# A change to a kernel

A Trainium2 kernel in raw Bass. Each change is traced through the code before it is run; then its result is given, and at the end why.

## The inputs

From the reference program:

~~~python
D_MODEL = 1024
BATCH = 1
SEQ = 256
DEPTH = 1
ATT_HEADS = 8
ATT_HEAD_DIM = 64
ATT_WIDTH = ATT_HEADS * ATT_HEAD_DIM
MOBA_BLOCK = 256
MOBA_TOPK = 3
MOBA_QBLOCK = 16
ROPE_THETA = 10000.0
HGRN_HEADS = 4
HGRN_KEY_DIM = 128
HGRN_VAL_DIM = 128
HGRN_FDIM = HGRN_HEADS * HGRN_KEY_DIM
HGRN_VDIM = HGRN_HEADS * HGRN_VAL_DIM
HGRN_CHUNK = 64
N_EXPERTS = 32
TOP_K = 4
D_EXPERT = 1024
SWIGLU_LIMIT = 7.0
SWIGLU_ALPHA = 1.702
MOE_BLOCK = 128
RMS_EPS = 1e-6
NEG = -1e30
IN_WIDTHS = [ATT_WIDTH, ATT_WIDTH, ATT_WIDTH,
             HGRN_FDIM, HGRN_FDIM, HGRN_VDIM, HGRN_VDIM,
             D_MODEL, D_MODEL]
D_IN = sum(IN_WIDTHS)
IN_SPLITS = list(np.cumsum(IN_WIDTHS)[:-1].tolist())
kernel_name = 'hybrid_moba_hgrn2_moe_block'
_drawn_inputs = setup_inputs
def setup_inputs(seed: int = 0) -> dict:
    key = jax.random.key(seed)
    ks = jax.random.split(key, 16)
    f32 = jnp.float32
    nrm = lambda k, shape, s: jax.random.normal(k, shape, f32) * s
    return {
        'x': jax.random.normal(ks[0], (BATCH, SEQ, D_MODEL), f32),
        'norm1_w': 1.0 + nrm(ks[1], (DEPTH, D_MODEL), 0.02),
        'w_in': nrm(ks[2], (DEPTH, D_MODEL, D_IN), D_MODEL ** -0.5),
        'moba_up': nrm(ks[3], (DEPTH, ATT_WIDTH, D_MODEL), ATT_WIDTH ** -0.5),
        'hgrn_lb_logits': nrm(ks[4], (DEPTH + 1, HGRN_FDIM), 0.1),
        'hgrn_norm_w': 1.0 + nrm(ks[5], (DEPTH, HGRN_VDIM), 0.02),
        'hgrn_up': nrm(ks[6], (DEPTH, HGRN_VDIM, D_MODEL), HGRN_VDIM ** -0.5),
        'w_out': nrm(ks[7], (DEPTH, D_MODEL, D_MODEL), D_MODEL ** -0.5),
        'norm2_w': 1.0 + nrm(ks[8], (DEPTH, D_MODEL), 0.02),
        'router_w': nrm(ks[9], (DEPTH, D_MODEL, N_EXPERTS), D_MODEL ** -0.5),
        'router_b': nrm(ks[10], (DEPTH, N_EXPERTS), 0.01),
        'w_gate_up': nrm(ks[11], (DEPTH, N_EXPERTS, D_MODEL, 2 * D_EXPERT), D_MODEL ** -0.5),
        'b_gate_up': nrm(ks[12], (DEPTH, N_EXPERTS, 2 * D_EXPERT), 0.01),
        'w_down': nrm(ks[13], (DEPTH, N_EXPERTS, D_EXPERT, D_MODEL), D_EXPERT ** -0.5),
        'b_down': nrm(ks[14], (DEPTH, N_EXPERTS, D_MODEL), 0.01),
        'final_norm_w': 1.0 + nrm(ks[15], (D_MODEL,), 0.02),
    }
def setup_inputs(seed=0):
    import zlib
    import numpy as np
    out = dict(_drawn_inputs(seed))
    spreads = {}
    factors = {'hgrn_lb_logits': 3.13,
     'hgrn_norm_w': 2.697,
     'b_gate_up': 8.0,
     'b_down': 8.0,
     'final_norm_w': 2.867}
    for name, (base, spread) in spreads.items():
        noise = np.random.default_rng([zlib.crc32(name.encode()), seed]).standard_normal(out[name].shape)
        drawn = base * np.exp(spread * noise) if base else spread * noise
        out[name] = __import__('jax').numpy.asarray(drawn.astype(out[name].dtype))
    for name, factor in factors.items():
        out[name] = (out[name] * factor).astype(out[name].dtype)
    return out
~~~

## The kernel

This version passes the check below. Parts that the changes do not touch are left out, as marked.

~~~python
import concourse.bass as bass
from concourse import mybir
from contextlib import ExitStack
F32 = mybir.dt.float32
F32R = mybir.dt.float32r
I32 = mybir.dt.int32
ALU = mybir.AluOpType
ACT = mybir.ActivationFunctionType
AX = mybir.AxisListType
P = 128
T = 256
TT = T // P
D = 1024
KD = D // P
HEADS, DH = 8, 64
GH, GK = 4, 128
CHUNK = 64
E = 32
# ... lines 19 to 27 left out
CYCLE = 5
SCALE = DH ** -0.5
# ... lines 30 to 38 left out
PIECES = [(FB, 1, "dve", ("C", 0), None), (QB, 0, "dve", ("C", 1), None), (QB, 1, "dve", ("B", 1), "f0")] + \
# ... lines 40 to 42 left out
    [(what, j, "dve", ("A", j % 2), "va1" if n < 2 else GATES[n - 2][0]) for n, (_, what, j) in enumerate(GATES)] + \
# ... lines 44 to 47 left out
AT_PIECE = {(p[0], p[1]): n for n, p in enumerate(PIECES)}
# ... lines 49 to 52 left out
def bank_units():
    u = [("rows", "dve")] + [(f"xT{tt}{j}", "act" if j else "dve") for tt in range(TT) for j in range(2)]
    u += [("f0", "act"), ("f1", "act"), ("q0", "dve"), ("q1", "dve")]
    u += [("qa0", "act"), ("D", "dve"), ("qa1", "act"), ("L6", "act"), ("X", "act")]
# ... lines 57 to 75 left out
AT_UNIT = {name: n for n, (name, _) in enumerate(UNITS)}
BANK_OF = [OWN_BANK.get(name, n % BANKS) for n, (name, _) in enumerate(UNITS)]
# ... lines 78 to 82 left out
class Steps:
    def __init__(self, eng, own):
        self.eng, self.own, self.count, self.last = eng, own, {}, None
    def did(self, ins, sem=None, by=1):
        sem = self.own if sem is None else sem
        key = sem.name
        self.count[key] = self.count.get(key, 0) + by
        ins.then_inc(sem, by)
        self.last = (sem, self.count[key])
    def settle(self):
        self.eng.wait_ge(*self.last)
def hybrid_block(nc, A, out):
    ctx = ExitStack()
    with ctx:
        def sb(name, shape, dt=F32):
            return ctx.enter_context(nc.sbuf_tensor(name, shape, dt))
        def sem(name):
            return ctx.enter_context(nc.semaphore(name))
# ... lines 101 to 124 left out
        XN = sb("XN", [P, TT, D])
        M = sb("M", [P, 13 * 1024])
        S = sb("S", [P, 8, 4096])
        X = sb("X", [P, TT, D])
# ... lines 129 to 132 left out
        SMALL = sb("SMALL", [P, 640])
# ... lines 134 to 140 left out
        SF = S[:].rearrange("p s n -> p (s n)")
        wr8 = [S[:, 8 - RING + s, :].rearrange("p (k n) -> p k n", k=KD) for s in range(RING)]
        wr4 = [S[:, 8 - RING + s, :].rearrange("p (k n) -> p k n", k=4) for s in range(RING)]
# ... lines 144 to 171 left out
        FW = mpage(6)
        SELT = sb("SELT", [P, T])
        hTe = mpage(0).rearrange("p (k s) -> p k s", k=KD)
        Y = mpage(1)
        gate, up = mpage(2)[:, 0:512], mpage(2)[:, 512:1024]
        sg, act = mpage(3)[:, 0:512], mpage(3)[:, 512:1024]
        actT = [mpage(4)[:, 512 * b:512 * b + 512].rearrange("p (c s) -> p c s", c=4) for b in range(2)]
        selT = SELT[:]
# ... lines 180 to 183 left out
        slots = [S[:, s, :] for s in range(8)] + [mpage(8, 4), EXTRA[:]]
# ... lines 185 to 189 left out
        ss, rstd, eps = SMALL[:, 0:2], SMALL[:, 2:4], SMALL[:, 4:5]
# ... lines 191 to 198 left out
        ssp = SMALL[:, 111:115].rearrange("p (t n) -> p t n", t=TT)
        ssb = SMALL[:, 115:117]
# ... lines 201 to 217 left out
        PS = [ctx.enter_context(nc.psum_tensor(f"PS{b}", [P, 512], F32)) for b in range(BANKS)]
        acc = [[PS[2 * t + n] for n in range(2)] for t in range(TT)]
        gu = [PS[4], PS[5]]
        gath, multi = PS[6], PS[7]
# ... lines 222 to 227 left out
        moe_small_loaded, bias_loaded, fw_loaded = sem("moe_small_loaded"), sem("bias_loaded"), sem("fw_loaded")
# ... lines 229 to 231 left out
        act_step, dve_step, pool_step = sem("act_step"), sem("dve_step"), sem("pool_step")
# ... lines 233 to 240 left out
        dx_ready, dx_exp, mix_step = sem("dx_ready"), sem("dx_exp"), sem("mix_step")
        round_moved, fin_step = sem("round_moved"), sem("fin_step")
        smax_ready, exp_ready, prob_ready = sem("smax_ready"), sem("exp_ready"), sem("prob_ready")
        osq_ready, rms_ready, sig_ready, yb_ready, mix_ready = (
            sem(n) for n in ("osq_ready", "rms_ready", "sig_ready", "yb_ready", "mix_ready"))
        root2_ready, rstd2_ready, xn2_ready = sem("root2_ready"), sem("rstd2_ready"), sem("xn2_ready")
# ... lines 247 to 254 stand in the diff
        hT_hi_ready, hT_lo_ready = sem("hT_hi_ready"), sem("hT_lo_ready")
        mix_hi_ready, mix_lo_ready = sem("mix_hi_ready"), sem("mix_lo_ready")
# ... lines 257 to 263 stand in the diff
        gath_filled, hTe_ready = sem("gath_filled"), sem("hTe_ready")
        gu_filled, gu_drained = sem("gu_filled"), sem("gu_drained")
        gate_ready, sigm_ready, act_ready = sem("gate_ready"), sem("sigm_ready"), sem("act_ready")
        up_ready = sem("up_ready")
        actT_filled, actT_ready = sem("actT_filled"), sem("actT_ready")
        y_filled, y_ready, moe_done = sem("y_filled"), sem("y_ready"), sem("moe_done")
# ... lines 270 to 284 left out
        wdn = A["w_down"].rearrange("l e (h p c) n -> (l e) h p (c n)", p=P, c=4)
        gu_slot = [w.rearrange("p (k n) -> p k n", k=2) for w in slots]
        dn_slot = [w.rearrange("p (k n) -> p k n", k=4) for w in slots]
# ... lines 288 to 290 left out
        def slot_src(e, m):
            src = wgu[e + m // 4, m % 4] if m < 8 else wdn[e + (m - 8) // 2, m % 2]
# ... lines 293 to 300 left out
        def _(sp):
            for tt in range(TT):
                sp.dma_start(X[:, tt, :], A["x"][0, tt * P:(tt + 1) * P, :]).then_inc(x_loaded[tt], 16)
            sp.dma_start(CST[:, 0:128], A["cst"][:, 0:128]).then_inc(ident_loaded, 16)
            def load(e, j, m):
                slot = ring(j, m)[0]
                sp.dma_start(slots[slot], slot_src(e, m)).then_inc(slot_loaded[slot], 16)
            for n, what in enumerate(LOADS):
                if what == GB1:
                    load(0, 0, 9)
                if what == "mu":
                    filled(sp, "kT1")
                    load(0, 0, 0)
                if what == "wo0":
                    filled(sp, "ya1")
                    load(0, 0, 1)
                if what == "wo1":
                    sp.wait_ge(yb_ready, 1)
                    load(0, 0, 3)
                if n >= RING:
                    filled(sp, last_unit[LOADS[n - RING]])
                s = n % RING
                dst = wr4[s] if what in ("mu", "hu") else wr8[s]
                if n == 0:
                    sp.dma_start(dst[:, :, 0:256], load_src[what][:, :, 0:256]).then_inc(first_loaded, 16)
                    sp.dma_start(dst[:, :, 256:512], load_src[what][:, :, 256:512]).then_inc(w_loaded[s], 16)
                else:
                    sp.dma_start(dst, load_src[what]).then_inc(w_loaded[s], 16)
                if n == 1:
                    sp.dma_start(CST[:, 128:], A["cst"][:, 128:]).then_inc(cst_loaded, 16)
                    sp.dma_start(MSK[:], A["lmask"].rearrange("p (m t) -> p m t", t=CHUNK)).then_inc(lmask_loaded, 16)
            filled(sp, "hu3")
            load(0, 0, 5)
            sp.wait_ge(mix_ready, 1)
            load(0, 0, 8)
            filled(sp, "wo10")
            for m in (2, 6):
                load(0, 0, m)
            filled(sp, "wo11")
            for m in (4, 7):
                load(0, 0, m)
            def used(p, m):
                if m >= 8 and m % 2:
                    sp.wait_ge(y_filled, p * 2 + (m - 8) // 2 + 1)
                elif m % 4 == 3:
                    sp.wait_ge(gu_filled, (p * 2 + m // 4) * 2 + 2)
                else:
                    sp.wait_ge(weights_used, p * 8 + (m - m // 4 if m < 8 else 6 + (m - 8) // 2) + 1)
# ... lines 349 to 355 left out
            with sp.Fori(0, 2) as c:
                for j in range(1, CYCLE + 1):
                    load_pair(c * CYCLE + j, c * (2 * CYCLE) + 2 * j, j)
            for j in range(1, CYCLE):
                load_pair(2 * CYCLE + j, 4 * CYCLE + 2 * j, j)
            last = E // 2 - 1
# ... lines 362 to 370 stand in the diff
                with sp.Fori(1, ROUNDS) as r:
                    with sp.If(most > r * CAP):
                        for m in range(12):
                            if m < SLOTS:
                                n = PER_ROUND[m] * SLOTS - SLOTS + m
                                used(r * (E // 2) + (n // 12 - E // 2), n % 12)
                            else:
                                used(r * (E // 2), m - SLOTS)
                            load(0, 0, m)
# ... lines 380 to 386 stand in the diff
            sp.wait_ge(out_stored, 16 * 2 * TT)
        @block.gpsimd
        def _(pool):
            st = Steps(pool, pool_step)
            st.did(nc.gpsimd.memset(reset, 1.0))
# ... lines 392 to 395 left out
            for raw, units, done in ((qraw, "qa", q_roped), (kraw, "ka", k_roped)):
                for tt in range(TT):
# ... lines 398 to 401 left out
                    cs = rcos[:, tt, :].unsqueeze(1).to_broadcast([P, HEADS, 32])
                    sn = rsin[:, tt, :].unsqueeze(1).to_broadcast([P, HEADS, 32])
                    st.settle()
                    for f in range(2):
                        nc.gpsimd.tensor_tensor(t1[:, :, f, :], r4[:, :, f, :], cs, ALU.mult)
# ... lines 407 to 410 left out
                    st.did(nc.gpsimd.tensor_tensor(r4[:, :, 1, :], t1[:, :, 1, :], t2[:, :, 1, :], ALU.add), done)
# ... lines 412 to 415 left out
        def _(se):
            st = Steps(se, act_step)
# ... lines 418 to 422 left out
            def root(dst, src, scale):
                return nc.scalar.activation(dst, src, ACT.Sqrt, bias=eps, scale=scale)
            se.wait_ge(eps_ready, 1)
            st.did(nc.scalar.activation(ssb[:, 0:1], eps, ACT.Sqrt))
            for tt in range(TT):
                se.wait_ge(x_loaded[tt], 16)
                st.did(nc.scalar.activation(XN[:, tt, :], X[:, tt, :], ACT.Square, accum_out=ss[:, tt:tt + 1]))
                st.settle()
                st.did(root(rroot[:, tt:tt + 1], ss[:, tt:tt + 1], 1.0 / D), root_ready)
# ... lines 432 to 444 left out
            for tt in range(TT):
                filled(se, f"xT{tt}1")
                for a in range(4):
                    ins = nc.scalar.activation(HT1[:, 4 + a, P * tt:P * tt + P], bank(f"xT{tt}1")[:, P * a:P * a + P],
                                               ACT.Copy, scale=n1w[:, 4 + a:5 + a])
# ... lines 450 to 468 left out
            def decays(n):
# ... lines 470 to 474 left out
                nc.scalar.activation(d4[:, :, 0, :], d4[:, :, 0, :], ACT.Exp, scale=-1.0)
# ... lines 476 to 514 left out
            def exps(h):
                se.wait_ge(smax_ready, h + 1)
                s = SM[:, h % 4, :]
                nc.scalar.activation(s[:, 0:128], s[:, 0:128], ACT.Exp, bias=nmx[:, 2 * h:2 * h + 1], scale=SCALE,
                                     accum_out=rsum[:, 2 * h:2 * h + 1])
                st.did(nc.scalar.activation(s[:, 128:384], s[:, 128:384], ACT.Exp, bias=nmx[:, 2 * h + 1:2 * h + 2],
                                            scale=SCALE, accum_out=rsum[:, 2 * h + 1:2 * h + 2]), exp_ready)
# ... lines 522 to 530 left out
            for j in range(2):
                filled(se, f"o{j}")
                nc.scalar.activation(sq[:, 512 * j:512 * j + 512], bank(f"o{j}")[:], ACT.Square).then_inc(osq_ready, 1)
# ... lines 534 to 588 left out
            def squares(tt, n):
                c = slice(512 * n, 512 * n + 512)
                wait_drained(se, f"wo{tt}{n}")
                st.did(nc.scalar.activation(XN[:, tt, c], X[:, tt, c], ACT.Square, accum_out=ssp[:, tt, n:n + 1]))
                st.settle()
                if n == 0:
                    st.did(nc.scalar.activation(ssb[:, tt:tt + 1], ssp[:, tt, 0:1], ACT.Identity, bias=eps, scale=1.0 / D))
                else:
                    st.did(nc.scalar.activation(rroot[:, tt:tt + 1], ssp[:, tt, 1:2], ACT.Sqrt,
                                                bias=ssb[:, tt:tt + 1], scale=1.0 / D), root2_ready)
# ... lines 599 to 610 left out
            se.dma_start(FW, A["final_norm_w"].unsqueeze(0).to_broadcast([P, D])).then_inc(fw_loaded, 16)
            se.wait_ge(lgmax_ready, 1)
            for tt in range(TT):
                st.did(nc.scalar.activation(cum[:, tt, :], lg[:, tt, :], ACT.Exp, bias=nm4[:, tt:tt + 1]), lgexp_ready)
            st.settle()
            nc.scalar.copy(nm4, nm4).then_inc(y_ready, 1)
            se.wait_ge(bias_ready, 1)
            se.dma_start(DN_B, A["b_down"][0]).then_inc(moe_small_loaded, 16)
            def expert(i, b):
                for half in range(2):
                    se.wait_ge(gate_ready, 2 * i + half + 1)
                    c = slice(256 * half, 256 * half + 256)
                    nc.scalar.activation(sg[:, c], gate[:, c], ACT.Sigmoid, scale=ALPHA).then_inc(sigm_ready, 1)
            def drain_y(i, b):
                se.wait_ge(y_filled, i + 1)
                rows = slice(64 * b, 64 * b + 64)
                nc.scalar.copy(Y[rows, 0:512], multi[0:64, :])
                nc.scalar.copy(Y[rows, 512:1024], multi[64:128, :]).then_inc(y_ready, 1)
            def pair(p, last=False):
                expert(p * 2, 0)
                se.wait_ge(selT_filled, p + 1)
                nc.scalar.copy(selT, gath[:, 0:T]).then_inc(selT_drained, 1)
# ... lines 633 to 639 stand in the diff
            se.wait_ge(rounds_ready, 1)
            most = se.value_load(CMI[0:1, 0:1], min_val=0, max_val=T)
            with se.Fori(0, E // 2 - 1) as p:
                pair(p)
            pair(E // 2 - 1, last=True)
            with se.If(most > CAP):
                with se.Fori(1, ROUNDS) as r:
                    with se.If(most > r * CAP):
                        with se.Fori(0, E // 2) as p:
                            pair(r * (E // 2) + p)
            nc.scalar.activation(ssb[:, 0:1], eps, ACT.Sqrt)
# ... lines 651 to 673 stand in the diff
            v = nc.vector
            def drain(name, ins):
                st.did(ins, drained_by["dve"])
            st.did(v.memset(eps, EPS), eps_ready)
            def unit_norm(tt):
                ve.wait_ge(root_ready, tt + 1)
                st.did(v.reciprocal(rstd[:, tt:tt + 1], rroot[:, tt:tt + 1]))
                st.settle()
                st.did(v.tensor_scalar(XN[:, tt, :], X[:, tt, :], rstd[:, tt:tt + 1], None, ALU.mult), xn_ready)
# ... lines 683 to 716 left out
            for h in range(GH):
                c = slice(T * h, T * h + T)
# ... lines 719 to 723 left out
            def silu(j):
                ve.wait_ge(sgq_ready, j + 1)
                c = slice(512 * j, 512 * j + 512)
# ... lines 727 to 786 left out
            st.did(v.tensor_scalar(SMALL[:, 608:609], eps, 1.0, None, ALU.mult), qk_ready)
# ... lines 788 to 795 left out
            take_level("D", DIAG)
# ... lines 797 to 840 left out
            for j in range(2):
                wait_drained(ve, f"ms{j}")
                c = slice(512 * j, 512 * j + 512)
                st.did(v.reciprocal(rms[:, c], rms[:, c]))
            ve.wait_ge(dve_step, st.count[dve_step.name])
            for h in range(GH):
                c = slice(T * h, T * h + T)
# ... lines 848 to 864 left out
            for j in range(4):
                c = slice(512 * j, 512 * j + 512)
# ... lines 867 to 873 left out
            for j in range(4):
                c = slice(512 * j, 512 * j + 512)
# ... lines 876 to 883 left out
            st.did(v.tensor_scalar(SMALL[:, 609:610], eps, 1.0, None, ALU.mult), mix_ready)
            def residual(tt, n):
# ... lines 886 to 893 left out
            def chosen(tt):
                ve.wait_ge(root2_ready, tt + 1)
                st.did(v.reciprocal(rstd[:, tt:tt + 1], rroot[:, tt:tt + 1]), rstd2_ready)
# ... lines 897 to 899 left out
                drain(f"lg{tt}", v.scalar_tensor_tensor(out=lt, in0=bank(f"lg{tt}")[:, 0:E], scalar=rstd[:, tt:tt + 1], in1=RB,
# ... lines 901 to 917 left out
            def first_places(tt):
# ... lines 919 to 923 left out
                for f in range(2):
                    ins = v.tensor_scalar(sel[:, tt, CAP * f:CAP * f + CAP], iota[:, 0:CAP], posm[:, tt, f:f + 1],
                                          rstd[:, tt:tt + 1], ALU.is_equal, ALU.mult)
# ... lines 927 to 933 left out
            residual(0, 0)
            residual(1, 0)
            residual(0, 1)
            turned_in(0)
            chosen(0)
            residual(1, 1)
# ... lines 940 to 944 left out
            def select(e):
                for tt in range(TT):
                    for f in range(2):
                        ins = v.tensor_scalar(sel[:, tt, CAP * f:CAP * f + CAP], iota[:, 0:CAP],
                                              posm[:, tt, bass.ds(e + f, 1)], rstd[:, tt:tt + 1],
# ... lines 950 to 961 left out
            def drain_gathered(p):
                for part, src in enumerate((gath, multi if isinstance(p, int) and p == 0 else gu[0])):
                    ve.wait_ge(gath_filled, p * 2 + part + 1)
                    v.tensor_tensor(hTe[:, 4 * part:4 * part + 4, :], src[:].rearrange("p (k s) -> p k s", k=4),
                                    n2w[:, 4 * part:4 * part + 4].unsqueeze(2).to_broadcast([P, 4, P]),
                                    ALU.mult).then_inc(hTe_ready, 1)
            def activate(i, half):
                c = slice(256 * half, 256 * half + 256)
                ve.wait_ge(gu_filled, i * 2 + half + 1)
                g2 = gu[half][:].rearrange("p (n f) -> p n f", f=2)
                v.tensor_scalar(gate[:, c], g2[:, :, 0], LIMIT, None, ALU.min).then_inc(gate_ready, 1)
                v.tensor_scalar(up[:, c], g2[:, :, 1], LIMIT, -LIMIT, ALU.min, ALU.max).then_inc(gu_drained, 1)
                ve.wait_ge(gu_drained, i * 2 + half + 3)
                v.scalar_tensor_tensor(out=up[:, c], in0=up[:, c], scalar=1.0, in1=gate[:, c],
                                       op0=ALU.add, op1=ALU.mult).then_inc(up_ready, 1)
                ve.wait_ge(up_ready, i * 2 + half + 1)
                ve.wait_ge(sigm_ready, i * 2 + half + 1)
                v.tensor_tensor(act.rearrange("p (c q) -> p q c", c=4)[:, 64 * half:64 * half + 64, :],
                                up[:, c].rearrange("p (q c) -> p q c", c=4), sg[:, c].rearrange("p (q c) -> p q c", c=4),
                                ALU.mult).then_inc(act_ready, 1)
            def drain_actT(i, b):
                ve.wait_ge(actT_filled, i + 1)
                v.tensor_copy(actT[b], (gu[1] if b else multi)[:].rearrange("p (c s) -> p c s", c=4)).then_inc(actT_ready, 1)
            def pair(p, e, last=False):
                activate(p * 2, 0)
                select_weighted(e)
                if not last:
                    select(e + 2)
                activate(p * 2, 1)
                drain_actT(p * 2, 0)
                activate(p * 2 + 1, 0)
                activate(p * 2 + 1, 1)
                drain_actT(p * 2 + 1, 1)
                if not last:
                    bias_selector(e + 2)
                    drain_gathered(p + 1)
            st.did(v.tensor_copy(SMALL[:, 611:612], eps), gu_drained)
            st.did(v.tensor_copy(SMALL[:, 612:613], eps), gu_drained)
# ... lines 1000 to 1016 left out
            filled(ve, "wT")
            drain("wT", v.tensor_copy(wT, bank("wT")[0:E, 0:T]))
            st.settle()
            most = ve.value_load(CMI[0:1, 0:1], min_val=0, max_val=T)
            with ve.Fori(0, E // 2 - 1) as p:
# ... lines 1022 to 1028 stand in the diff
                        v.tensor_scalar(posm, posm, -float(CAP), None, ALU.add).then_inc(round_moved, 1)
                        bias_selector(0)
                        ve.wait_ge(round_moved, r)
                        select(0)
                        drain_gathered(r * (E // 2))
                        with ve.Fori(0, E // 2 - 1) as p:
# ... lines 1035 to 1058 stand in the diff
            n_unit = [0]
            def claim(name):
                for user in BANK_USER[name]:
                    wait_drained(pe, user)
                return bank(name)
            def begin(name):
# ... lines 1065 to 1077 left out
            def transposed(name, tt, j):
                ps = begin(name)
                for a in range(4):
                    k = 4 * j + a
                    ins = tr(ps[:, P * a:P * a + P], XN[:, tt, P * k:P * k + P], ident)
# ... lines 1083 to 1091 left out
            for tt in range(TT):
                for j in range(2):
                    wait_drained(pe, f"xT{tt}{j}")
                for a in range(2):
                    for k in range(KD):
                        ins = mm(ps[:, T * a + P * tt:T * a + P * tt + P], w[:, k, P * a:P * a + P],
# ... lines 1098 to 1102 left out
            def split_T(name, what, j, hi=hT_hi, lo=hT_lo, lo_there=(hT_lo_ready, 1), kn=KD):
# ... lines 1104 to 1107 left out
                for a in range(2):
                    for w, x in ((w_h, hi), (w_l, hi), (w_h, lo)):
# ... lines 1110 to 1113 left out
                        for k in range(kn):
                            ins = mm(ps[:, T * a:T * a + T], w[:, k, P * a:P * a + P], x[:, k, :],
                                     start=(k == 0 and w is w_h and x is hi), stop=(k == kn - 1 and x is lo))
                end(ins)
            def split(name, what, tt, hi=hT_hi, lo=hT_lo, lo_there=(hT_lo_ready, 1)):
# ... lines 1119 to 1122 left out
                rows = slice(P * tt, P * tt + P)
                pe.wait_ge(hi_ready, n + 1)
                for k in range(KD):
                    mm(ps[:].rearrange("p (j n) -> p j n", j=2), hi[:, k, rows], w_h[:, k], start=(k == 0), stop=False)
                wait_lo(what, 1)
                for k in range(KD):
                    mm(ps[:], hi[:, k, rows], w_l[:, k, :], start=False, stop=False)
                pe.wait_ge(*lo_there)
                for k in range(KD):
                    ins = mm(ps[:].rearrange("p (j n) -> p j n", j=2), lo[:, k, rows], w_h[:, k], start=False,
# ... lines 1133 to 1137 left out
            def level(name):
                if name == "D":
# ... lines 1140 to 1150 left out
                for h in range(GH):
                    if name == "X":
                        ins = mm(ps[:, P * h:P * h + P], lhs[:, h, 0:P], rhs[:, h, P:T], start=True, stop=True)
                    elif name == "L6":
                        for b in range(2):
                            c = C * (GH * b + h)
                            ins = mm(ps[0:C, c:c + C], lhs[:, h, P * b:P * b + C],
                                     rhs[:, h, P * b + C:P * b + P], start=True, stop=True)
                    else:
                        for b in range(2):
                            for o in (0, C):
                                c = slice(P * b + o, P * b + o + C)
                                ins = mm(ps[o:o + C, C * (GH * b + h):C * (GH * b + h) + C], lhs[:, h, c], rhs[:, h, c],
# ... lines 1164 to 1173 left out
            def scores(h):
                both = begin(f"sc{h}"), bank(f"sc{h + 1}")
                claim(f"sc{h + 1}")
                for c, q, k in ((0, 0, 0), (128, 1, 1), (256, 1, 0)):
                    for f, ps in enumerate(both):
                        r = slice(64 * f, 64 * f + 64)
                        ins = mm(ps[:, c:c + P], qT[r, h // 2, P * q:P * q + P], kT[r, h // 2, P * k:P * k + P],
# ... lines 1181 to 1191 left out
            def recurrent_out(j):
                ps = begin(f"o{j}")
                for a in range(2):
                    h, o = 2 * j + a, T * a
                    c = slice(P * h, P * h + P)
                    for b in range(2):
                        ins = mm(ps[:, o + P * b:o + P * b + P], ib[:, b, c],
                                 AT[:, GH * b + h].rearrange("p f t -> p (f t)"), start=True, stop=(b == 0))
                    ins = mm(ps[:, o + P:o + T], ib[:, 0, c], CT[:, h, :], start=False, stop=True)
                end(ins)
            split("qa0", QA, 0)
            level("D")
# ... lines 1204 to 1238 left out
            for j in range(2):
                ps = begin(f"ms{j}")
                pe.wait_ge(osq_ready, j + 1)
                end(mm(ps[:], ones, sq[:, 512 * j:512 * j + 512], start=True, stop=True))
# ... lines 1243 to 1246 left out
            for j in range(2):
                ps = begin(f"ya{j}")
                for a in range(2):
                    for q, k, c in ((0, 0, 0), (1, 1, 128), (1, 0, 256)):
                        for f in range(2):
                            h = 4 * j + 2 * a + f
                            ins = mm(ps[64 * f:64 * f + 64, T * a + P * q:T * a + P * q + P],
# ... lines 1254 to 1262 left out
            def mixed():
# ... lines 1264 to 1267 left out
                def high(tt, ks):
                    for k in ks:
                        mm(ps[tt][:].rearrange("p (j n) -> p j n", j=2), mix_hi[:, k, P * tt:P * tt + P], w_h[:, k],
                           start=(k == 0), stop=False)
                def rest(tt, ks):
                    for k in ks:
                        mm(ps[tt][:], mix_hi[:, k, P * tt:P * tt + P], w_l[:, k, :], start=False, stop=False)
# ... lines 1275 to 1286 left out
                for tt in range(TT):
                    for k in range(KD):
                        ins = mm(ps[tt][:].rearrange("p (j n) -> p j n", j=2), mix_lo[:, k, P * tt:P * tt + P], w_h[:, k],
# ... lines 1290 to 1292 left out
            def keep_clock(n, free_bank):
                for _ in range(n):
                    mm(free_bank[:], ident, CST[:, 0:512], start=True, stop=True)
# ... lines 1296 to 1298 left out
            def high1(ps, tt):
                pe.wait_ge(hi_ready, n + 1)
                for k in range(KD):
                    mm(ps[:].rearrange("p (j n) -> p j n", j=2), mix_hi[:, k, P * tt:P * tt + P], w1_h[:, k],
                       start=(k == 0), stop=False)
            def rest1(ps, tt):
                wait_lo("wo1", 1)
                for k in range(KD):
                    mm(ps[:], mix_hi[:, k, P * tt:P * tt + P], w1_l[:, k, :], start=False, stop=False)
            def low1(ps, tt):
                for k in range(KD):
                    ins = mm(ps[:].rearrange("p (j n) -> p j n", j=2), mix_lo[:, k, P * tt:P * tt + P], w1_h[:, k],
                             start=False, stop=(k == KD - 1))
                end(ins, f"wo{tt}1")
            def turned_x1(tt, half):
                ps = claim(f"x1T{tt}{half}")
                wait_drained(pe, f"wo{tt}{half}")
                for a in range(4):
                    c = 512 * half + P * a
                    ins = tr(ps[:, P * a:P * a + P], X[:, tt, c:c + P], ident)
                end(ins, f"x1T{tt}{half}")
            def logits(tt, half):
                ps = claim(f"lg{tt}") if half == 0 else bank(f"lg{tt}")
                wait_drained(pe, f"x1T{tt}{half}")
                for k in range(4 * half, 4 * half + 4):
                    ins = mm(ps[:, 0:E], HT[:, k, P * tt:P * tt + P], RW[:, k, :], start=(k == 0), stop=(k == KD - 1))
                if half:
                    end(ins, f"lg{tt}")
            def places(tt):
                ps = claim(f"pos{tt}")
                pe.wait_ge(mask_ready, tt + 1)
                ins = mm(ps[:, 0:E], ucum, mask[:, tt, :], start=True, stop=(tt == 0))
                if tt:
                    ins = mm(ps[:, 0:E], ones, mask[:, 0, :], start=False, stop=True)
# ... lines 1333 to 1335 left out
            def first_gather(tt, part):
                for a in range(4):
                    ins = mm((multi if part else gath)[:, P * a:P * a + P], hidden(tt, 4 * part + a), sel[:, tt, :],
                             start=(tt == 0 and a == 0), stop=(tt == 1), skip_group_check=True)
# ... lines 1340 to 1366 left out
            for part in range(2):
                first_gather(1, part).then_inc(gath_filled, 1)
            def gather(p):
                pe.wait_ge(sel_ready, p + 1)
                for part, dst in enumerate((gath, gu[0])):
                    for a in range(4):
                        for tt in range(TT):
                            ins = mm(dst[:, P * a:P * a + P], hidden(tt, 4 * part + a), sel[:, tt, :],
                                     start=(tt == 0), stop=(tt == TT - 1))
                    ins.then_inc(gath_filled, 1)
            def totals():
                ps = bank("all")
                for tt in range(TT):
                    ins = mm(ps[:, 0:E], ones, mask[:, tt, :], start=(tt == 0), stop=(tt == TT - 1))
# ... lines 1381 to 1386 left out
            def combine():
                for tt in range(TT):
                    for n in range(2):
                        mm(acc[tt][n][:], selT[:, P * tt:P * tt + P], Y[:, 512 * n:512 * n + 512],
                           start=False, stop=True, skip_group_check=True)
            def arrived(at, m):
                r, c, j = at
                slot, before = ring(j, m)
                pe.wait_ge(slot_loaded[slot], r * (16 * PER_ROUND[slot]) + c * 96 + (before * 16 + 16))
                return slot
            def gate_up(at, i, m, b, opening):
                tok = slice(CAP * b, CAP * b + CAP)
                def one(half, k, slot, kk):
                    for g in range(2):
                        c = 1024 * g + 512 * half
                        ins = mm(gu[half][64 * g:64 * g + 64, :], hTe[:, k, tok], gu_slot[slot][:, kk, c:c + 512],
                                 start=(k == 0), stop=(k == KD - 1))
                    return ins
                for s in range(4):
                    if opening and m == 0 and s == 2:
                        pe.wait_ge(hTe_ready, 2)
                    slot = arrived(at, m + s)
                    if s < 3:
                        for kk in range(2):
                            for half in range(2):
                                if s == 0 and kk == 0:
                                    pe.wait_ge(gu_drained, i * 2 + half + 1)
                                ins = one(half, 2 * s + kk, slot, kk)
                        ins.then_inc(weights_used, 1)
                        if s == 2:
                            if opening:
                                pe.wait_ge(bias_ready, 1)
                            for half in range(2):
                                mm(gu[half][:], pick[:, b].rearrange("p g s -> p (g s)"),
                                   bias_parts[:, 512 * half:512 * half + 512], start=False, stop=False,
                                   skip_group_check=True)
                            if opening and m == 0:
                                totals()
                    else:
                        for half in range(2):
                            for kk in range(2):
                                ins = one(half, 6 + kk, slot, kk)
                            ins.then_inc(gu_filled, 1)
            def act_T(i, b):
                pe.wait_ge(act_ready, i * 2 + 2)
                if b:
                    pe.wait_ge(gu_drained, i * 2 + 4)
                else:
                    pe.wait_ge(y_ready, i + 1)
# ... lines 1436 to 1455 stand in the diff
                for tt in range(TT):
                    for n in range(2):
                        mm(acc[tt][n][:], wT[:, P * tt:P * tt + P], DN_B[:, 512 * n:512 * n + 512],
                           start=True, stop=True, skip_group_check=True)
            def add_residual():
                for tt in range(TT):
# ... lines 1462 to 1468 stand in the diff
                pe.wait_ge(hTe_ready, 1 if opening else p * 2 + 2)
                gate_up(at, i, 0, 0, opening)
                if not opening:
                    pe.wait_ge(y_ready, i + 1)
                    combine()
                else:
                    start_acc()
                pe.wait_ge(selw_ready, p + 1)
                for tt in range(TT):
                    ins = tr(gath[:, P * tt:P * tt + P], selw[:, tt, :], ident)
                ins.then_inc(selT_filled, 1)
                act_T(i, 0)
                if residual:
                    add_residual()
                gate_up(at, i + 1, 4, 1, False)
                down(at, i, 8, 0)
                act_T(i + 1, 1)
# ... lines 1486 to 1498 stand in the diff
                    pair(0, c, j)
            pair(0, 2, 1)
            pair(0, 2, 2, residual=True)
# ... lines 1502 to 1508 stand in the diff
                        gather(r * (E // 2))
                        pair(r, 0, 0, first=True)
                        with pe.Fori(0, 2) as c:
                            for j in range(1, CYCLE + 1):
                                pair(r, c, j)
# ... lines 1514 to 1526 stand in the diff
    import numpy as np
    c = np.zeros((P, 1152), np.float32)
    r = np.arange(P)
    c[:, 0:128] = np.eye(P)
    c[:, 128:256] = r[:, None] < r[None, :]
# ... lines 1532 to 1549 left out
def kernel(**inputs):
# ... lines 1551 to 1560 left out
    out = nc.dram_tensor("out_0_dram", (1, T, D), F32, kind="ExternalOutput").ap()
# ... lines 1562 to 1564 left out
~~~

## The check

Each version is built for the chip and then run in the instruction-level simulator with its race detector on. The run must end, and the outputs must be finite and agree with the reference within bounds. A version can fail by a data race, a semaphore race, a deadlock, NaN or inf, wrong values, a read of memory that it has not written, or a refusal by the build. The simulator fills memory that was never written with NaN and refuses most reads of bytes that still belong to an earlier tile.

## Change 1, to the kernel above

~~~diff
--- before.py
+++ after.py
@@ -247,8 +247,8 @@
         first_sel_ready = sem("first_sel_ready")
         lgmax_ready, lgexp_ready, mask_ready, wts_ready, rounds_ready = (
             sem(n) for n in ("lgmax_ready", "lgexp_ready", "mask_ready", "wts_ready", "rounds_ready"))
-        weighted, root3_ready, rstd_ready, out_ready, out_stored, last_y_ready = (
-            sem(n) for n in ("weighted", "root3_ready", "rstd_ready", "out_ready", "out_stored", "last_y_ready"))
+        root3_ready, rstd_ready, out_ready, out_stored, last_y_ready, left_y_filled = (
+            sem(n) for n in ("root3_ready", "rstd_ready", "out_ready", "out_stored", "last_y_ready", "left_y_filled"))
         squared = [sem(f"squared{n}") for n in range(2)]
         ident_loaded = sem("ident_loaded")
         hi_ready, lo_ready = sem("hi_ready"), {"dve": sem("lo_ready_dve"), "pool": sem("lo_ready_pool")}
@@ -257,7 +257,7 @@
         ya_lo_ready, o_ready, o_hi_ready = sem("ya_lo_ready"), sem("o_ready"), sem("o_hi_ready")
         first_loaded, cst_loaded, router_loaded = sem("first_loaded"), sem("cst_loaded"), sem("router_loaded")
         slot_loaded = [sem(f"slot_loaded{s}") for s in range(SLOTS)]
-        last_loaded = sem("last_loaded")
+        right_loaded = [sem(f"right_loaded{n}") for n in range(2)]
         weights_used = sem("weights_used")
         selw_ready = sem("selw_ready")
         sel_ready, selT_filled, selT_drained = sem("sel_ready"), sem("selT_filled"), sem("selT_drained")
@@ -362,9 +362,10 @@
             load_pair(last, E - 2, CYCLE, stop=11)
             used(last, 11 - SLOTS)
             last_slot = ring(CYCLE, 11)[0]
-            for part, done in ((0, slot_loaded[last_slot]), (1, last_loaded)):
-                sp.dma_start(S[:, last_slot, 2048 * part:2048 * part + 2048],
-                             wdn[E - 1, 1, :, 2048 * part:2048 * part + 2048]).then_inc(done, 16)
+            half = wdn[E - 1, 1].rearrange("p (c n) -> p c n", c=4)
+            for cs, left, done in ((slice(0, 4), 0, slot_loaded[last_slot]), (slice(0, 2), 512, right_loaded[0]),
+                                   (slice(2, 4), 512, right_loaded[1])):
+                sp.dma_start(dn_slot[last_slot][:, cs, left:left + 512], half[:, cs, left:left + 512]).then_inc(done, 16)
             sp.wait_ge(rounds_ready, 1)
             most = sp.value_load(CMI[0:1, 0:1], min_val=0, max_val=T)
             with sp.If(most > CAP):
@@ -380,7 +381,7 @@
                         with sp.Fori(0, 3) as c:
                             for j in range(1, CYCLE + 1):
                                 load_pair(r * (E // 2) + c * CYCLE + j, c * (2 * CYCLE) + 2 * j, j)
-            for n, (tt, half) in enumerate(((0, 0), (0, 1), (1, 0))):
+            for n, (tt, half) in enumerate(((0, 1), (0, 0), (1, 1))):
                 c = slice(512 * half, 512 * half + 512)
                 sp.wait_ge(out_ready, n + 1)
                 sp.dma_start(out[0, tt * P:(tt + 1) * P, c], XN[:, tt, c]).then_inc(out_stored, 16)
@@ -633,7 +634,7 @@
                 expert(p * 2 + 1, 1)
                 drain_y(p * 2, 0)
                 if last:
-                    se.wait_ge(y_filled, p * 2 + 2)
+                    se.wait_ge(left_y_filled, 1)
                     nc.scalar.copy(Y[64:128, 0:512], multi[0:64, :]).then_inc(y_ready, 1)
                 else:
                     drain_y(p * 2 + 1, 1)
@@ -651,23 +652,22 @@
             done = st.count[act_step.name]
             for tt in range(TT):
                 se.wait_ge(moe_done, tt + 1)
-                for n in range(2):
-                    if n == 1:
-                        se.wait_ge(weighted, tt + 1)
-                    nc.scalar.activation(up, acc[tt][n][:], ACT.Square,
-                                         accum_out=ssp[:, tt, n:n + 1]).then_inc(squared[n], 1)
-                    se.wait_ge(squared[n], tt + 1)
-                    if n == 0:
-                        done += 1
-                        nc.scalar.activation(ssb[:, tt:tt + 1], ssp[:, tt, 0:1], ACT.Identity, bias=eps,
-                                             scale=1.0 / D).then_inc(act_step, 1)
-                se.wait_ge(act_step, done)
+                nc.scalar.activation(up, acc[tt][0][:], ACT.Square, accum_out=ssp[:, tt, 0:1]).then_inc(squared[0], 1)
+                se.wait_ge(squared[0], tt + 1)
+                done += 1
+                nc.scalar.activation(ssb[:, tt:tt + 1], ssp[:, tt, 0:1], ACT.Identity, bias=eps,
+                                     scale=1.0 / D).then_inc(act_step, 1)
+            se.wait_ge(act_step, done)
+            for tt in range(TT):
+                se.wait_ge(moe_done, TT + tt + 1)
+                nc.scalar.activation(up, acc[tt][1][:], ACT.Square, accum_out=ssp[:, tt, 1:2]).then_inc(squared[1], 1)
+                se.wait_ge(squared[1], tt + 1)
                 nc.scalar.activation(rroot[:, tt:tt + 1], ssp[:, tt, 1:2], ACT.Sqrt, bias=ssb[:, tt:tt + 1],
                                      scale=1.0 / D).then_inc(root3_ready, 1)
             se.wait_ge(rstd_ready, 2)
-            nc.scalar.activation(XN[:, 1, 512:1024], XN[:, 1, 512:1024], ACT.Copy, scale=rstd[:, 1:2]).then_inc(act_step, 1)
+            nc.scalar.activation(XN[:, 1, 0:512], XN[:, 1, 0:512], ACT.Copy, scale=rstd[:, 1:2]).then_inc(act_step, 1)
             se.wait_ge(act_step, done + 1)
-            se.dma_start(out[0, P:2 * P, 512:1024], XN[:, 1, 512:1024]).then_inc(out_stored, 16)
+            se.dma_start(out[0, P:2 * P, 0:512], XN[:, 1, 0:512]).then_inc(out_stored, 16)
         @block.vector
         def _(ve):
             st = Steps(ve, dve_step)
@@ -1022,7 +1022,7 @@
                 pair(p, p * 2)
             pair(E // 2 - 1, E - 2, last=True)
             ve.wait_ge(y_filled, E)
-            v.tensor_copy(Y[64:128, 512:1024], multi[64:128, :]).then_inc(last_y_ready, 1)
+            v.tensor_copy(Y[64:128, 512:1024], gath[64:128, :]).then_inc(last_y_ready, 1)
             with ve.If(most > CAP):
                 with ve.Fori(1, ROUNDS) as r:
                     with ve.If(most > r * CAP):
@@ -1035,24 +1035,18 @@
                             pair(r * (E // 2) + p, p * 2)
                         pair(r * (E // 2) + (E // 2 - 1), E - 2, last=True)
             f = Steps(ve, fin_step)
-            def weigh(tt, n):
-                ve.wait_ge(*((moe_done, tt + 1) if n else (squared[0], tt + 1)))
-                c = slice(512 * n, 512 * n + 512)
-                f.did(v.tensor_tensor(XN[:, tt, c], acc[tt][n][:], FW[:, c], ALU.mult), weighted if n else None)
-            def scale(tt, halves):
+            ve.wait_ge(fw_loaded, 16)
+            for tt in range(TT):
+                ve.wait_ge(squared[0], tt + 1)
+                f.did(v.tensor_tensor(XN[:, tt, 0:512], acc[tt][0][:], FW[:, 0:512], ALU.mult))
+            for tt in range(TT):
                 ve.wait_ge(root3_ready, tt + 1)
                 f.did(v.reciprocal(rstd[:, tt:tt + 1], rroot[:, tt:tt + 1]), rstd_ready)
                 f.settle()
-                for n in halves:
-                    c = slice(512 * n, 512 * n + 512)
-                    f.did(v.tensor_scalar(XN[:, tt, c], XN[:, tt, c], rstd[:, tt:tt + 1], None, ALU.mult), out_ready)
-            ve.wait_ge(fw_loaded, 16)
-            weigh(0, 1)
-            weigh(0, 0)
-            weigh(1, 1)
-            scale(0, (0, 1))
-            weigh(1, 0)
-            scale(1, (0,))
+                f.did(v.scalar_tensor_tensor(out=XN[:, tt, 512:1024], in0=acc[tt][1][:], scalar=rstd[:, tt:tt + 1],
+                                             in1=FW[:, 512:1024], op0=ALU.mult, op1=ALU.mult), out_ready)
+                if tt == 0:
+                    f.did(v.tensor_scalar(XN[:, 0, 0:512], XN[:, 0, 0:512], rstd[:, 0:1], None, ALU.mult), out_ready)
         @block.tensor
         def _(pe):
             mm, tr = nc.tensor.matmul, nc.tensor.transpose
@@ -1436,20 +1430,46 @@
                 for c in range(4):
                     ins = tr((gu[1] if b else multi)[:, P * c:P * c + P], act[:, P * c:P * c + P], ident)
                 ins.then_inc(actT_filled, 1)
-            def down(at, i, m, b, final=False):
+            def down(at, i, m, b):
                 pe.wait_ge(actT_ready, i + 1)
                 if b:
                     pe.wait_ge(y_ready, i + 1)
                 for kh in range(2):
                     slot = arrived(at, m + kh)
                     for k in range(4):
-                        if final and kh == 1 and k == 2:
-                            pe.wait_ge(last_loaded, 16)
                         for n in range(2):
                             ins = mm(multi[64 * n:64 * n + 64, :], actT[b][:, k, 64 * kh:64 * kh + 64],
                                      dn_slot[slot][:, k, 512 * n:512 * n + 512],
                                      start=(kh == 0 and k == 0), stop=(kh == 1 and k == 3))
                     ins.then_inc(y_filled if kh else weights_used, 1)
+            def combined(tt, n):
+                mm(acc[tt][n][:], selT[:, P * tt:P * tt + P], Y[:, 512 * n:512 * n + 512],
+                   start=False, stop=True, skip_group_check=True).then_inc(moe_done, 1)
+            def last_down(at, i, finish):
+                pe.wait_ge(actT_ready, i + 1)
+                pe.wait_ge(y_ready, i + 1)
+                def one(slot, kh, k, n):
+                    return mm((gath if n else multi)[64 * n:64 * n + 64, :], actT[1][:, k, 64 * kh:64 * kh + 64],
+                              dn_slot[slot][:, k, 512 * n:512 * n + 512], start=(kh == 0 and k == 0), stop=(kh == 1 and k == 3))
+                slot = arrived(at, 10)
+                for k in range(4):
+                    for n in range(2):
+                        ins = one(slot, 0, k, n)
+                ins.then_inc(weights_used, 1)
+                slot = arrived(at, 11)
+                for k in range(4):
+                    ins = one(slot, 1, k, 0)
+                ins.then_inc(left_y_filled, 1)
+                pe.wait_ge(right_loaded[0], 16)
+                for k in range(2):
+                    one(slot, 1, k, 1)
+                if finish:
+                    pe.wait_ge(y_ready, E + 1)
+                    combined(0, 0)
+                pe.wait_ge(right_loaded[1], 16)
+                for k in range(2, 4):
+                    ins = one(slot, 1, k, 1)
+                ins.then_inc(y_filled, 1)
             def start_acc():
                 wait_drained(pe, "wT")
                 pe.wait_ge(moe_small_loaded, 16)
@@ -1462,7 +1482,7 @@
                     for n in range(2):
                         mm(acc[tt][n][:], ident, X[:, tt, 512 * n:512 * n + 512], start=False, stop=True,
                            skip_group_check=True)
-            def pair(r, c, j, first=False, last=False, residual=False, final=False):
+            def pair(r, c, j, first=False, last=False, residual=False, final=False, finish=False):
                 at, p = (r, c, j), r * (E // 2) + c * CYCLE + j
                 i = p * 2
                 opening = first and isinstance(r, int)
@@ -1486,13 +1506,17 @@
                 pe.wait_ge(selT_drained, p + 1)
                 if not last:
                     gather(p + 1)
-                down(at, i + 1, 10, 1, final=final)
-            def last_pairs():
+                if final:
+                    last_down(at, i + 1, finish)
+                else:
+                    down(at, i + 1, 10, 1)
+            def last_pairs(finish):
                 for j in range(3, CYCLE):
                     pair(0, 2, j)
-                pair(0, 2, CYCLE, last=True, final=True)
-                pe.wait_ge(y_ready, E + 1)
-                pe.wait_ge(last_y_ready, 1)
+                pair(0, 2, CYCLE, last=True, final=True, finish=finish)
+                if not finish:
+                    pe.wait_ge(y_ready, E + 1)
+                    pe.wait_ge(last_y_ready, 1)
             pair(0, 0, 0, first=True)
             with pe.Fori(0, 2) as c:
                 for j in range(1, CYCLE + 1):
@@ -1502,7 +1526,7 @@
             pe.wait_ge(rounds_ready, 1)
             most = pe.value_load(CMI[0:1, 0:1], min_val=0, max_val=T)
             with pe.If(most > CAP):
-                last_pairs()
+                last_pairs(False)
                 with pe.Fori(1, ROUNDS) as r:
                     with pe.If(most > r * CAP):
                         pe.wait_ge(gu_drained, r * (2 * E) + 2)
@@ -1514,13 +1538,15 @@
                         for j in range(1, CYCLE + 1):
                             pair(r, 2, j, last=(j == CYCLE))
                         pe.wait_ge(y_ready, (r + 1) * E + 1)
+                for n in range(2):
+                    for tt in range(TT):
+                        combined(tt, n)
             with pe.Else():
-                last_pairs()
-            for tt in range(TT):
-                for n in range(2):
-                    ins = mm(acc[tt][n][:], selT[:, P * tt:P * tt + P], Y[:, 512 * n:512 * n + 512],
-                             start=False, stop=True, skip_group_check=True)
-                ins.then_inc(moe_done, 1)
+                last_pairs(True)
+                combined(1, 0)
+                pe.wait_ge(last_y_ready, 1)
+                for tt in range(TT):
+                    combined(tt, 1)
 _INS = ['x', 'norm1_w', 'w_in', 'moba_up', 'hgrn_lb_logits', 'hgrn_norm_w', 'hgrn_up', 'w_out', 'norm2_w', 'router_w',
         'router_b', 'w_gate_up', 'b_gate_up', 'w_down', 'b_down', 'final_norm_w']
 def shape_constants():
~~~

### Trace

1. The hunks in diff order.
- Semaphores: `weighted` and `last_loaded` go; `left_y_filled` and `right_loaded[0..1]` come (net +1).
- SP, last weight half: three DMAs by column half into `dn_slot[last_slot]`, on `slot_loaded[last_slot]`, `right_loaded[0]` and `right_loaded[1]`.
- SP stores: order (0,1), (0,0), (1,1).
- ACT `pair(last)`: waits `left_y_filled` before reading `multi[0:64]`.
- ACT tail: left squares for both tt, then right squares and roots; it scales and stores `XN[:, 1, 0:512]`.
- DVE: the last right Y comes from `gath[64:128]`; the tail is rewritten with a `scalar_tensor_tensor`.
- PE: `down` loses `final`; `combined` and `last_down` are added; `pair` and `last_pairs` take `finish`; `moe_done` now counts 1 to 4.

2. Weight DMAs. Does the split cover and match what the matmuls read? `half` is `wdn[E - 1, 1]`, [128, 4096], viewed as [128, 4, 1024]; `dn_slot` views a 4096-wide slot the same way. The pieces are c 0-3 columns 0-511, c 0-1 columns 512-1023, and c 2-3 columns 512-1023. Together they cover 4×1024 exactly once. Partitions stay in dim 0 and shapes agree. `last_down` reads left k 0-3 after `arrived(at, 11)`, right k 0-1 after `right_loaded[0]`, and right k 2-3 after `right_loaded[1]`. Every read is behind its own DMA's full 16. The Trainium skill warns that two in-flight DMAs sharing a semaphore can meet a wait early; here each piece has its own, and `slot_loaded[last_slot]` still gets a single 16 for this load.

3. Reuse of that slot. `used(last, 11 - SLOTS)` stands before all three DMAs. A later round's reload of m = 11 waits on `y_filled`, which `last_down` increments only on its final right matmul, after all left matmuls. Matmuls complete in program order per the Trainium skill's TensorE page, so no read is overtaken.

4. PE counts. The old `down` gave one `weights_used` for kh = 0 and one `y_filled` for kh = 1. `last_down` gives `weights_used` after the m = 10 matmuls (the last `ins` is k = 3, n = 1) and one `y_filled` at the end, so totals are unchanged: `y_filled` reaches E = 32. `left_y_filled` goes to 1 in either branch of the If.

5. Is `gath` free when right columns are written there? In the last pair `tr(gath[...])` fills it, ACT copies it to `selT`, and PE waits `pe.wait_ge(selT_drained, p + 1)` just before `last_down`. `gather(p + 1)` is skipped because `last` is set. The first matmul has start=True into rows 64-127, which clears only that bank's quadrants 2 and 3; the left group uses `multi` rows 0-63. The two groups lie in different banks, so neither start clears the other's bits. `multi` itself is guarded by `pe.wait_ge(y_ready, i + 1)`: i = 31 gives 32, being the initial increment plus 31 drains.

6. Bank conflicts during the overlap. ACT reads `multi` (PS7) after `left_y_filled`. From there PE writes only `gath` (PS6) and the accumulators (PS0-PS3), never PS7. DVE reads `gath[64:128]` after `y_filled` 32, after which PE writes only accumulators in the Else path. In the other branch `last_pairs(False)` waits `y_ready` 33 and `last_y_ready` 1 before `gather` reuses PS6 or a later `act_T` reuses PS7.

7. `combined(0, 0)` inside the open `gath` group: are its operands complete? It reads `selT` (step 5) and Y columns 0-511, all rows. Rows 0-63 come from `drain_y(p * 2, 0)`, counted in `y_ready` 32; rows 64-127 come from the last copy, `y_ready` 33 = E + 1, which is waited for. The matmul targets PS0 with start=False, so it adds to bits set earlier and does not disturb PS6. DVE's write to Y columns 512-1023 does not overlap. The right `combined` calls stand behind `last_y_ready` 1.

8. Can the new waits form a cycle? PE needs `y_ready` 33, ACT gives it after `left_y_filled`, and PE has issued that already. PE needs `right_loaded`, which SP starts after earlier weight use. PE needs `last_y_ready`, which DVE gives after `y_filled` 32 and before its tail. ACT's `moe_done` 1 and 2 need only left data. No party waits for a later act of its own.

9. `moe_done` order. Finish: (0,0) in `last_down`, (1,0), then (0,1), (1,1). The rounds branch loops n outside tt and gives the same order. ACT waits 1 and 2 for left, then `TT + tt + 1` = 3 and 4 for right: a match in both branches.

10. ACT tail. `up` is scratch: could DVE still be reading it at `moe_done` 1? DVE's last read precedes `act_ready`, the transposes, `actT_ready` and `last_down`, so it is done. Each later square overwrites `up` after the preceding `squared` wait. `done` rises by 2 for the two Identity results, and `se.wait_ge(act_step, done)` precedes both Sqrt bias reads. The Sqrt input is behind `squared[1]`, tt + 1.

11. ACT against DVE on accumulators. DVE reads `acc[tt][0]` after `squared[0]` tt + 1, when ACT's read of that bank is finished. ACT may then be on another bank: PS2 beside PS0, or PS1 beside PS2. DVE reads `acc[tt][1]` after `root3_ready` tt + 1, which follows the square of that bank. PE's write to each bank precedes its `moe_done`.

12. DVE operands. `scalar_tensor_tensor` has one PSUM tensor input, FW in SBUF behind `fw_loaded`, and a [P, 1] scalar behind `f.settle()` on `rstd_ready`. The result is acc × rstd × FW, algebraically the old two steps. Output is fp32 in SBUF, which is legal.

13. The removed `weighted` semaphore formerly ordered ACT's read of DVE-written XN. Who orders `XN[:, 1, 0:512]` now? DVE writes it in the first loop, incrementing only `fin_step`; ACT waits `rstd_ready` 2. Two later DVE reciprocals raise that semaphore, and DVE itself waited for the first of them before the second. The Trainium skill gives VectorE a strict FIFO, with engine-attached updates firing on completion. The in-place scaling of `XN[:, 0, 0:512]` likewise follows `f.settle()` on a later instruction, plus a whole intervening operation. The link that looked missing is carried by `rstd_ready`.

14. Stores. `out_ready` 1 is XN[0] right, 2 is XN[0] left, 3 is XN[1] right; SP stores in that order. ACT stores XN[1] left after `act_step` done + 1. Four stores make 64 = 16·2·TT. XN's earlier PE uses precede `moe_done`.

15. Some helpers (`ring`, `hidden`, the page arithmetic) are left out; the diff leaves them unchanged. The riskiest new access is `combined(0, 0)` reading Y in the middle of the right-hand accumulation, closed by `pe.wait_ge(y_ready, E + 1)`. Next is ACT's XN read, closed by `rstd_ready` 2. No fault was found in counts, banks or values, so the forecast is a pass.

Verdict before the run: it passes the check (chance of passing: 90 in 100).

### Result

The version passed the check.

## Why change 1 passed

A near version failed with a semaphore race:

~~~text
SemaphoreRace: PE (I-9003) waits for semaphore $194 last_loaded >= 16, which can be met by SP (I-789) (incremented it to 16) and also by SP (I-790) (incremented it to 32): on hardware the wait may pass after either.
~~~

From that version to this one:

~~~diff
--- before.py
+++ after.py
@@ -258,5 +258,5 @@
         first_loaded, cst_loaded, router_loaded = sem("first_loaded"), sem("cst_loaded"), sem("router_loaded")
         slot_loaded = [sem(f"slot_loaded{s}") for s in range(SLOTS)]
-        last_loaded = sem("last_loaded")
+        right_loaded = [sem(f"right_loaded{n}") for n in range(2)]
         weights_used = sem("weights_used")
         selw_ready = sem("selw_ready")
@@ -364,6 +364,6 @@
             last_slot = ring(CYCLE, 11)[0]
             half = wdn[E - 1, 1].rearrange("p (c n) -> p c n", c=4)
-            for cs, left, done in ((slice(0, 4), 0, slot_loaded[last_slot]), (slice(0, 2), 512, last_loaded),
-                                   (slice(2, 4), 512, last_loaded)):
+            for cs, left, done in ((slice(0, 4), 0, slot_loaded[last_slot]), (slice(0, 2), 512, right_loaded[0]),
+                                   (slice(2, 4), 512, right_loaded[1])):
                 sp.dma_start(dn_slot[last_slot][:, cs, left:left + 512], half[:, cs, left:left + 512]).then_inc(done, 16)
             sp.wait_ge(rounds_ready, 1)
@@ -1461,5 +1461,5 @@
                     ins = one(slot, 1, k, 0)
                 ins.then_inc(left_y_filled, 1)
-                pe.wait_ge(last_loaded, 16)
+                pe.wait_ge(right_loaded[0], 16)
                 for k in range(2):
                     one(slot, 1, k, 1)
@@ -1467,5 +1467,5 @@
                     pe.wait_ge(y_ready, E + 1)
                     combined(0, 0)
-                pe.wait_ge(last_loaded, 32)
+                pe.wait_ge(right_loaded[1], 16)
                 for k in range(2, 4):
                     ins = one(slot, 1, k, 1)
~~~

The easiest place to break was the last weight half, now three DMAs where there were two. Both right-hand pieces are issued back to back by SP, and PE must wait for them separately: k 0-1 before `one(slot, 1, k, 1)`, then k 2-3.

The near version put both on `last_loaded` and waited for 16, then 32. Its message names the first wait: 16 `can be met by SP (I-789) (incremented it to 16) and also by SP (I-790) (incremented it to 32)`. The Trainium skill's DMA page gives the reason: a DMA's 16 is built from up to 16 engines that finish independently, so part of the second piece's count can fill the first wait while the first piece is still landing. SP issue order does not help. The page's rule is one semaphore per in-flight slot.

Here `right_loaded[0]` and `right_loaded[1]` each get one increment of 16 and one wait, `pe.wait_ge(right_loaded[0], 16)` and `pe.wait_ge(right_loaded[1], 16)`, so only the intended DMA can meet each. The kernel before the change had a single DMA on `last_loaded`. The simulator pass settles nothing about a chip.

The trace in hindsight. The forecast was right. Step 2 decided it: each piece has "its own" semaphore, tied to the skill's warning about shared ones; the near version fails exactly there.

Step 3 is false in "A later round's reload of m = 11 waits on `y_filled`". For m = 11 the round calls `used(r * (E // 2), m - SLOTS)`; `slots` lists 10 pages, so the index is 1 and the wait is on `weights_used`. The `y_filled` guard belongs to the load with m below `SLOTS` whose previous occupant has `n % 12` equal to 11. That slot mapping rests on left-out `ring` and `PER_ROUND`. The conclusion stands.

Step 8's "ACT's `moe_done` 1 and 2 need only left data" holds for the operands alone. PE issues in order, so in the Else branch `combined(0, 0)` stands behind `pe.wait_ge(right_loaded[0], 16)` and `combined(1, 0)` behind `pe.wait_ge(right_loaded[1], 16)`. Neither wait depends on the ACT tail, so the step's conclusion of no cycle stands.

The pass settles, for the simulator and the branch that the run took, the doubts of steps 6, 11 and 13 on banks and XN.

To carry over. When one DMA is split into pieces that are consumed separately, check that each piece still in flight has its own completion semaphore, since rising thresholds on a shared one do not tell which piece landed.
